# Gated delta-rule layer with causal convolution, windowed pooling and output projections

A Trainium2 kernel in raw Bass, and a series of changes to it. Each change is traced through the code, then its result is given.

Each compute engine runs `delta` once per head, fifteen times in a `Fori(1, NH)` loop and once more for `NH`, while the PE's `fill` slips in the following head's projection: 48 K-tiles in 12 weight pieces that the sync queue loads, ACT splits into `whi` and DVE into `wlo`. Inside a head, six levels build a triangular inverse in `xm`. The PE writes a product to `D0` and `D1`, ACT copies it to `p1`, the PE multiplies `p1` with `xm` into `D2` and `D3`, DVE merges the result under the `level` mask, and the PE transposes `xm` back into `D0` for ACT to copy to `ym`. Named semaphores with counts computed from the head and level numbers order the engines, and the `*_round` semaphores close a head. Later blocks form the output projections and the windowed pooling.

## The inputs

The reference program's inputs, by name, type and shape:

~~~text
x_prompt: float32 [1, 256, 2048]
x_sample: float32 [8, 8, 2048]
state_delta: float32 [1, 8, 32, 128, 128]
cache_conv: float32 [1, 8, 3, 8192]
cache_pool: float32 [1, 8, 15, 4096]
norm_w: float32 [2, 2048]
final_norm_w: float32 [2048]
delta_w_in: float32 [1, 2048, 12352]
delta_conv_w: float32 [1, 4, 8192]
delta_a_log: float32 [1, 32]
delta_dt_bias: float32 [1, 32]
delta_o_norm_w: float32 [1, 128]
delta_w_out: float32 [1, 4096, 2048]
pool_w_in: float32 [1, 2048, 8192]
pool_w_group: float32 [1, 4, 1024, 1024]
pool_scale: float32 [1, 4096]
pool_w_out: float32 [1, 4096, 2048]
~~~

## The kernel

This version passes the check below. Parts that the changes do not touch are left out, as marked.

~~~python
import concourse.bass as bass
from concourse import mybir
P = 128
NPT, NSEQ, SLEN = 256, 8, 8
T = NPT + NSEQ * SLEN
DM, DI = 2048, 4096
KT = DM // P
NH = DM // P
QKV = 2 * DM + DI
TAPS = 4
SW = SLEN + TAPS - 1
S_AT = NPT + TAPS - 1
CW = S_AT + NSEQ * SW
CV = CW - (TAPS - 1)
WINDOWS = (2, 4, 8, 16)
NG = len(WINDOWS)
PB = max(WINDOWS) - 1
PSW = SLEN + PB
PS_AT = PB + NPT
PW = PS_AT + NSEQ * PSW
EPS = 1e-6
NEG = -1e30
LEVELS = 7
S_LEVELS = 3
PK = 4
LEAD = 2
F32, F32R, U8 = mybir.dt.float32, mybir.dt.float32r, mybir.dt.uint8
ALU = mybir.AluOpType
ACT = mybir.ActivationFunctionType
HEADS = 4
OUT_A = HEADS + 12 * NH
POOL = OUT_A + 64
OUT_B = POOL + 40 * NG
J_POOL = 16
J_OUT_B = J_POOL + 12 * NG
V_SCALE, V_O = 3 * KT, 5 * KT
GC, NBETA, HBETA, NBE, EGC, DEC = (5 * k for k in range(6))
EGL = 30
def build(nc, x_prompt, x_sample, state_delta, cache_conv, cache_pool, norm_w, final_norm_w, delta_w_in,
          delta_conv_w, delta_a_log, delta_dt_bias, delta_o_norm_w, delta_w_out, pool_w_in, pool_w_group,
          pool_scale, pool_w_out, y_prompt, y_sample, new_sd_p, new_cc_p, new_cp_p, new_sd_s, new_cc_s, new_cp_s):
    def place(at, name, shape, dt=F32):
        size = 1 if dt == U8 else 4
        for n in shape:
            size *= n
        t = nc.alloc_sbuf_tensor_at(name, [P] + list(shape), dt, offset=at[0])
        at[0] += (size + 31) // 32 * 32
        return t
# ... lines 49 to 143 left out
    ps = nc.alloc_psum_tensor("ps", [P, 8, 512], F32)
    D0, D1, D2, D3 = (ps[:, n, :] for n in (4, 5, 6, 7))
    ht_dram = nc.dram_tensor("ht_save", (P, KT * T), F32, kind="Internal").ap()
    gc_dram = nc.dram_tensor("gc_rows", (NH * 5, P), F32, kind="Internal").ap()
    sems = {}
    def E(name):
        if name not in sems:
            sems[name] = nc.alloc_semaphore(name)
        return sems[name]
# ... lines 153 to 156 left out
    ENG = ("pe", "act", "dve", "pool")
    def rounds(eng, n):
        for e in ENG:
            eng.wait_ge(E(f"{e}_round"), n)
    def blocks(v, n):
        return v.rearrange("p (u c) -> p u c", u=n)
    def wide(v, n):
        return v.rearrange("p (u o) -> p u o", o=1).to_broadcast([P, n, P])
    def conv_strips(t, n0, n1, skip, take):
        v = t[:, n0:n1, S_AT:].rearrange("p n (b s) -> p n b s", s=SW)
        return v[:, :, :, skip:skip + take]
    def sample_cols(n0, n1):
        return silu[:, n0:n1, NPT:CV].rearrange("p n (b s) -> p n b s", s=SW)[:, :, :, TAPS - 1:]
    def toks(v):
        return v.rearrange("p n (b s) -> p n b s", s=SLEN)
    def pool_strips(t, skip, take):
        return t[:, :, PS_AT:].rearrange("p n (b s) -> p n b s", s=PSW)[:, :, :, skip:skip + take]
    def load(sp, n, slot, halves):
        if not (isinstance(n, int) and n < 4):
            sp.wait_ge(E("w_hi"), n - 3)
            sp.wait_ge(E("w_lo"), n - 3)
        for dst, src in halves:
            sp.dma_start(dst, src).then_inc(E(f"w_landed{slot}"), 16)
    def one_block(slot, w3, k0, c1):
        dst = wraw[:, slot, :].rearrange("p (k c) -> p k c", k=PK)
        return ((dst[:, 0:2, :], w3[:, k0:k0 + 2, bass.ds(c1, 256)]),
                (dst[:, 2:4, :], w3[:, k0 + 2:k0 + 4, bass.ds(c1, 256)]))
    def split_hi(act, n, slot, width=1024):
        act.wait_ge(E(f"w_landed{slot}"), (n - slot) * 8 + 32)
        if not (isinstance(n, int) and n < 4):
            act.wait_ge(E("w_used"), n - 3)
        nc.scalar.activation(whi[:, slot, 0:width], wraw[:, slot, 0:width], ACT.Copy).then_inc(E("w_hi"), 1)
    def split_lo(dve, n, slot, width=1024):
        dve.wait_ge(E("w_hi"), n + 1)
        nc.vector.tensor_tensor(wlo[:, slot, 0:width], wraw[:, slot, 0:width], whi[:, slot, 0:width].bitcast(F32),
                                ALU.subtract).then_inc(E("w_lo"), 1)
# ... lines 193 to 202 left out
    with nc.Block() as block:
        @block.sync
        def _(sp):
            def two_blocks(slot, k0, c1, c2):
                dst = wraw[:, slot, :].rearrange("p (k c) -> p k c", k=PK)
                return ((dst[:, :, 0:P], w_in[:, k0:k0 + PK, bass.ds(c1, P)]),
                        (dst[:, :, P:2 * P], w_in[:, k0:k0 + PK, bass.ds(c2, P)]))
# ... lines 210 to 225 left out
            def cache_rows(i):
                cc = cache_conv[0].rearrange("b r c -> (b r) c")
                for n0, n1, c0 in ((0, 1, i * P), (1, 2, i * P + DM), (2, 4, i * 256 + 2 * DM)):
                    sp.dma_start(cc_in[0:24, n0:n1, :].rearrange("p n c -> p (n c)"), cc[:, bass.ds(c0, (n1 - n0) * P)]
                                 ).then_inc(E("cc_landed"), 16)
            def head_piece(i, n, j):
                load(sp, n + j, j % 4, two_blocks(j, PK * j, i * P, i * P + DM) if j < 4 else
                     one_block(j % 4, w_in, PK * (j % 4), i * 256 + (2 * DM if j < 8 else QKV)))
            def decays(d):
                sp.dma_start(dec[:].rearrange("p u c -> p (u c)"),
                             gc_dram.rearrange("r c -> (r c)")[bass.ds(d * (5 * P), 5 * P)].partition_broadcast(P)
                             ).then_inc(E("dec_landed"), 16)
            def states_in(d):
                sd = state_delta[0].rearrange("b h d e -> d h b e")
                for v in range(2):
                    sp.dma_start(s_s[:, :, v, :], sd[:, bass.ds(d * 2 + v, 1), :, :].rearrange("d h b e -> d (h b) e")
                                 ).then_inc(E("state_landed"), 16)
# ... lines 243 to 251 left out
            def cache_store(i):
                sp.wait_ge(E("cc_out"), i + 1)
                s_rows, p_rows = new_cc_s[0].rearrange("b r c -> (b r) c"), new_cc_p[0, 0]
                for n0, n1, c0 in ((0, 1, i * P), (1, 2, i * P + DM), (2, 4, i * 256 + 2 * DM)):
                    v = cc_out[:, n0:n1, :].rearrange("p n c -> p (n c)")
                    sp.dma_start(s_rows[:, bass.ds(c0, (n1 - n0) * P)], v[0:24, :]).then_inc(E("cc_dma"), 16)
                    sp.dma_start(p_rows[:, bass.ds(c0, (n1 - n0) * P)], v[24:27, :]).then_inc(E("cc_dma"), 16)
# ... lines 259 to 306 left out
        def _(pool):
            gp = nc.gpsimd
            for t in (ident, mask_p, tri_p, blk_s):
                gp.memset(t[:], 0.0 if t in (ident, mask_p) else 1.0).then_inc(E("consts"), 1)
            gp.memset(ones[:], 1.0).then_inc(E("consts"), 1)
            gp.memset(minushalf[:], -0.5).then_inc(E("consts"), 1)
            gp.memset(lv[:], 1.0).then_inc(E("consts"), 1)
            gp.memset(seqmask[:], 1.0).then_inc(E("consts"), 1)
            pool.wait_ge(E("consts"), 8)
            def keep_where(out, in_, base, pattern, cm, fill, op=ALU.is_ge):
                return gp.affine_select(out=out, in_=in_, compare_op=op, fill=fill, base=base, pattern=pattern,
                                        channel_multiplier=cm)
            NB = P // SLEN
# ... lines 320 to 328 left out
            for h in range(2):
                gp.tensor_copy(shift[:, 64 * h:64 * h + 64], ident[:, 64:P]).then_inc(E("consts"), 1)
            pool.wait_ge(E("consts"), 16)
            for step, (base, pattern, cm) in enumerate(((0, [[-SLEN, NSEQ]], 1), (SLEN - 1, [[SLEN, NSEQ]], -1))):
                for h in range(2):
                    v = seqmask[64 * h:64 * h + 64, :]
                    keep_where(v, v, base, pattern, cm, 0.0).then_inc(E("consts"), 1)
                    pool.wait_ge(E("consts"), 16 + 2 * step + h + 1)
            for step in range(3):
# ... lines 338 to 343 left out
                    keep_where(v, v, base, pattern, cm, 0.0).then_inc(E("consts"), 1)
                pool.wait_ge(E("consts"), 20 + LEVELS * (step + 1))
            gp.tensor_copy(level[:], lv[:]).then_inc(E("c_all"), 1)
            pool.wait_ge(E("x_lo"), KT)
            pool.wait_ge(E("ht_saved"), 16)
            gp.memset(convin[:, :, 0:TAPS - 1], 0.0).then_inc(E("conv_zero"), 1)
            for e in ("pe", "act", "dve"):
                pool.wait_ge(E(f"{e}_round"), 1)
            gp.memset(ud_s[:], 0.0)
            gp.memset(p1[:], 0.0)
            gp.memset(small[:], 0.0).then_inc(E("pool_round"), 1)
            def delta(n):
                rounds(pool, n)
                pool.wait_ge(E("ident"), 1)
                for u in range(5):
                    last = gp.tensor_tensor(xm[:, u, :], ident[:], ones[:], ALU.mult)
                last.then_inc(E("x_init"), 1)
                pool.wait_ge(E("sum_sb"), n)
                gp.tensor_tensor(small[:, 8:14], small[:, 0:6], minushalf[:, 0:6], ALU.pow).then_inc(E("rnorm"), 1)
                pool.wait_ge(E("rnorm"), n)
                pool.wait_ge(E("cur"), n)
                gp.tensor_tensor(small[:, 16:20].rearrange("p (v c) -> p v c", v=2),
                                 small[:, 8:10].rearrange("p (o c) -> p o c", o=1).to_broadcast([P, 2, 2]),
                                 cur[:, EGC:EGC + 4].rearrange("p (v c) -> p v c", v=2), ALU.mult)
                gp.tensor_tensor(small[:, 20:21], small[:, 10:11], cur[:, EGC + 4:EGC + 5], ALU.mult).then_inc(E("rqe"), 1)
                pool.wait_ge(E("dec"), n)
                pool.wait_ge(E("qk_r"), n)
                for v in range(2):
                    gp.tensor_tensor(amat[:, 2 * v:2 * v + 2, :], qk_r[:, 0:2, :], dec[:, 2 * v:2 * v + 2, :], ALU.mult)
                gp.tensor_tensor(amat[:, 4, :], qk_r[:, 2, :], dec[:, 4, :], ALU.mult).then_inc(E("a_mat"), 1)
                pool.wait_ge(E("k_tok"), n)
                gp.tensor_tensor(k_m[:], k_tok[:, 2:3, :].to_broadcast([P, NSEQ, P]), wide(seqmask[:], NSEQ), ALU.mult
                                 ).then_inc(E("k_m"), 1)
                pool.wait_ge(E("ksqs_ps"), n)
                sv = s_s[:].rearrange("p b v c -> p (b v) c")
                gp.tensor_tensor(sv, sv, wide(cur[:, EGL + 4:EGL + 20], 16), ALU.mult).then_inc(E("s_scaled"), 1)
                pool.wait_ge(E("osum_sb"), n)
                gp.tensor_tensor(small[:, 32:37], small[:, 24:29], minushalf[:, 0:5], ALU.pow).then_inc(E("ro"), 1)
                pool.wait_ge(E("ro"), n)
                gp.tensor_tensor(small[:, 40:41], ones[:, 0:1], ones[:, 0:1], ALU.mult).then_inc(E("pool_round"), 1)
            with pool.Fori(1, NH) as i:
                delta(i)
            delta(NH)
        @block.scalar
        def _(act):
# ... lines 389 to 430 left out
            def loop_of(i):
                return not isinstance(i, int)
            def qk_evac(i, used):
                act.wait_ge(E("w_used"), used)
                if loop_of(i):
                    act.wait_ge(E("conv"), i * 16)
                sc.activation(convin[:, 0:2, TAPS - 1:S_AT], ps[:, 0:2, 0:NPT], ACT.Copy)
                sc.activation(conv_strips(convin, 0, 2, TAPS - 1, SLEN), toks(ps[:, 0:2, NPT:T]), ACT.Copy
                              ).then_inc(E("qk_evac"), 1)
            def v_evac(i, used):
                act.wait_ge(E("w_used"), used)
                if loop_of(i):
                    act.wait_ge(E("conv"), i * 16)
                sc.activation(convin[:, 2:4, TAPS - 1:S_AT], ps[:, 2:4, 0:NPT], ACT.Copy)
                sc.activation(conv_strips(convin, 2, 4, TAPS - 1, SLEN), toks(ps[:, 2:4, NPT:T]), ACT.Copy
                              ).then_inc(E("v_evac"), 1)
            def z_evac(i, used):
                act.wait_ge(E("w_used"), used)
                if loop_of(i):
                    act.wait_ge(E("gate"), i)
                sc.activation(zraw[:], ps[:, 0:2, 0:T], ACT.Copy).then_inc(E("z_evac"), 1)
            def cc_evac(i):
                if loop_of(i):
                    act.wait_ge(E("conv"), i * 16)
                act.wait_ge(E("cc_t"), i + 1)
                sc.activation(conv_strips(convin, 0, 4, 0, TAPS - 1),
                              D0[:, 384:480].rearrange("p (n b r) -> p n b r", n=4, b=NSEQ), ACT.Copy
                              ).then_inc(E("cc_evac"), 1)
            def cc_tail(i):
                if loop_of(i):
                    act.wait_ge(E("cc_o"), i)
                act.wait_ge(E("qk_evac"), i + 1)
                act.wait_ge(E("v_evac"), i + 1)
                sc.activation(tail[:, :, 0:24].rearrange("p n (b r) -> p n b r", b=NSEQ),
                              conv_strips(convin, 0, 4, SLEN, TAPS - 1), ACT.Copy)
                sc.activation(tail[:, :, 24:27], convin[:, :, NPT:NPT + 3], ACT.Copy).then_inc(E("tail"), 1)
            def cc_store(i):
                if loop_of(i):
                    act.wait_ge(E("cc_dma"), i * 96)
                act.wait_ge(E("cc_o"), i + 1)
                sc.activation(cc_out[0:27, :, :], blocks(D3[0:27, :], 4), ACT.Copy).then_inc(E("cc_out"), 1)
            def halves(v, k):
                return v.rearrange("p (j h b) -> p j h b", h=2, b=1 << k)[:, :, 1, :]
            def copy_units(dst, name, samples):
                last = sc.activation(dst[:, 0:4, :], blocks(D0, 4), ACT.Copy)
                if samples:
                    last = sc.activation(dst[:, 4, :], D1[:, 0:P], ACT.Copy)
                last.then_inc(E(name), 1)
            def decays(n):
                act.wait_ge(E("diff"), n)
                sc.activation(dec[:], dec[:], ACT.Exp).then_inc(E("dec"), 1)
            def delta(n, split, cached, next_decays):
# ... lines 483 to 489 left out
                for q in range(2):
                    sc.activation(samp[:, q, :].rearrange("p (o b s) -> p o b s", o=2, b=NSEQ),
                                  sample_cols(q, q + 1).to_broadcast([P, 2, NSEQ, SLEN]), ACT.Copy)
                sc.activation(samp[:, 2, :].rearrange("p (o b s) -> p o b s", o=2, b=NSEQ), sample_cols(2, 4), ACT.Copy
                              ).then_inc(E("samp"), 1)
                split(1)
                act.wait_ge(E("kv_ps"), n)
                for q, bank in ((1, D1), (0, D0)):
                    for u in range(3):
                        last = sc.activation(sq_tok[:, q, P * u:P * u + P], bank[:, P * u:P * u + P], ACT.Square,
# ... lines 500 to 508 left out
                sc.activation(kq_in[:, 1, :], samp[:, 0, 0:64], ACT.Copy).then_inc(E("k_t"), 1)
                split(3)
                act.wait_ge(E("xt"), (n - 1) * LEVELS + 1)
                copy_units(ym, "y", True)
                act.wait_ge(E("at_ps"), n)
                sc.activation(a_t[:, 0:4, :], blocks(D2, 4), ACT.Copy)
                sc.activation(a_t[:, 4, :], D3[:, 0:P], ACT.Copy).then_inc(E("a_t"), 1)
                for k in range(1, LEVELS):
                    act.wait_ge(E("lp"), (n - 1) * (LEVELS - 1) + k)
                    last = sc.activation(halves(p1[:, 0:4, :].rearrange("p u c -> p (u c)"), k), halves(D0, k), ACT.Copy)
                    if k < S_LEVELS:
                        last = sc.activation(halves(p1[:, 4, :], k), halves(D1[:, 0:P], k), ACT.Copy)
                    last.then_inc(E("p"), 1)
                    if k < 6:
                        split(3 + k)
                    act.wait_ge(E("xt"), (n - 1) * LEVELS + (k + 1))
                    copy_units(ym, "y", k < S_LEVELS)
                    if k == 4:
                        next_decays()
                    if k == 2:
                        act.wait_ge(E("ksqs_ps"), n)
                        sc.activation(ksqs[:], blocks(D3[:, 0:256], 2), ACT.Copy).then_inc(E("ksqs"), 1)
                act.wait_ge(E("u0_ps"), n)
                sc.activation(u_m[:], blocks(D1[:, 0:384], 3), ACT.Copy).then_inc(E("u0"), 1)
                act.wait_ge(E("s0_ps"), n)
                if loop_of(n):
                    act.wait_ge(E("delta_out"), n * 48 - 32)
                elif n > 1:
                    act.wait_ge(E("delta_out"), 48 * n - 32)
                sc.activation(s_p[:], blocks(D0[:, 0:256], 2), ACT.Copy).then_inc(E("s0"), 1)
                split(9)
                act.wait_ge(E("u1_ps"), n)
                sc.activation(u_m[:, 0:2, :], blocks(D2[:, 0:256], 2), ACT.Copy).then_inc(E("u1"), 1)
                split(10)
                act.wait_ge(E("o_all"), n)
                for u in range(5):
                    sc.activation(p1[:, u, :], o_m[:, u, :], ACT.Square, accum_out=small[:, 48 + u:49 + u]
                                  ).then_inc(E("osq"), 1)
                split(11)
                act.wait_ge(E("osq"), n * 5)
                sc.activation(small[:, 60:61], ones[:, 0:1], ACT.Copy).then_inc(E("act_round"), 1)
            act.wait_ge(E("x_lo"), KT)
            act.wait_ge(E("ht_saved"), 16)
# ... lines 552 to 561 left out
            z_evac(0, HEADS + 12)
            act.wait_ge(E("t_exp"), 1)
            decays(1)
            sc.activation(small[:, 61:62], ones[:, 0:1], ACT.Copy).then_inc(E("act_round"), 1)
            with act.Fori(1, NH) as i:
                def split(j, i=i):
                    split_hi(act, i * 12 + (HEADS + LEAD + j), (LEAD + j) % 4)
                    if j == 3:
                        qk_evac(i, i * 12 + (HEADS + 4))
                    if j == 7:
                        v_evac(i, i * 12 + (HEADS + 8))
                        cc_tail(i)
                    if j == 9:
                        cc_store(i)
                delta(i, split, lambda i=i: cc_evac(i), lambda i=i: decays(i + 1))
                z_evac(i, i * 12 + (HEADS + 12))
            delta(NH, lambda j: None, lambda: None, lambda: None)
        @block.vector
        def _(dve):
# ... lines 581 to 604 left out
            def low_x(k):
                dve.wait_ge(E("x_hi"), k + 1)
                v.tensor_tensor(xlo[:, k, :], sq[:, k % 4, :], xhi[:, k, :].bitcast(F32), ALU.subtract
                                ).then_inc(E("x_lo"), 1)
# ... lines 609 to 680 left out
            def conv_weights(i):
                v.tensor_copy(cwcur[:], convw[:, bass.ds(i, 1), :, :].rearrange("p h q t -> p (h q) t"))
                v.tensor_copy(gc_next[:], table[:, bass.ds(i, 1), GC:GC + 5].rearrange("p h c -> p (h c)")
                              ).then_inc(E("next"), 1)
            def conv(i, half, j):
                done = i * 16 + 8 * half
                if j == 0:
                    dve.wait_ge(E("next"), i + 1)
                    dve.wait_ge(E("cc_evac"), i + 1)
                    dve.wait_ge(E("v_evac" if half else "qk_evac"), i + 1)
                    dve.wait_ge(E("conv_zero"), 1)
                for q in range(2 * half, 2 * half + 2):
# ... lines 693 to 699 left out
            def decay_exponents(i):
                dve.wait_ge(E("dec_landed"), i * 16 + 16)
                for u in range(5):
                    last = v.scalar_tensor_tensor(dec[:, u, :], dec[:, u, :], gc_next[:, u:u + 1],
                                                  mask_p[:] if u < 4 else mask_s[:], ALU.add, ALU.add)
                last.then_inc(E("diff"), 1)
            def delta(n, d, split, conv_next, weights_next, decays_next):
# ... lines 707 to 731 left out
                for u in range(5):
                    last = v.scalar_tensor_tensor(lmat[:, u, :], D0[:, P * (u % 2 if u < 4 else 2):P * (u % 2 if u < 4 else 2) + P],
                                                  cur[:, NBETA + u:NBETA + u + 1], dec[:, u, :], ALU.mult, ALU.mult)
                last.then_inc(E("l_mat"), 1)
# ... lines 736 to 739 left out
                dve.wait_ge(E("l_mat"), n)
                v.copy_predicated(xm[:], level[:, 0:1, :].to_broadcast([P, 5, P]), lmat[:]).then_inc(E("x"), 1)
                split(3)
                for k in range(1, LEVELS):
                    dve.wait_ge(E("c_all"), 1)
                    dve.wait_ge(E(f"lx{k}"), n)
                    last = v.copy_predicated(xm[:, 0:4, :], level[:, k:k + 1, :].to_broadcast([P, 4, P]), blocks(D2, 4))
                    if k < S_LEVELS:
                        last = v.copy_predicated(xm[:, 4, :], level[:, k, :], D3[:, 0:P])
                    last.then_inc(E("x"), 1)
                    if k < 6:
                        split(3 + k)
                    if k == 3:
                        decays_next()
                    if k >= 3:
                        conv_next(0, k - 3)
                    if k == 4:
                        dve.wait_ge(E("ksqs_t"), n)
                        dve.wait_ge(E("rqe"), n)
                        v.scalar_tensor_tensor(vb[:, 4, :], D3[:, 256:384], cur[:, NBE + 4:NBE + 5], vb[:, 4, :], ALU.mult, ALU.add
                                               ).then_inc(E("r4"), 1)
                        v.tensor_scalar(o_m[:, 4, :], D3[:, 384:512], small[:, 20:21], None, ALU.mult).then_inc(E("o4"), 1)
                    if k >= 5:
                        conv_next(1, k - 5)
                dve.wait_ge(E("u0"), n)
                v.tensor_tensor(ud[:], u_m[:, 0:2, :], wide(cur[:, DEC:DEC + 4:2], 2), ALU.mult).then_inc(E("ud0"), 1)
                for q in range(2):
                    r = slice(64 * q, 64 * q + 64)
                    last = v.tensor_scalar(ud_s[r, q, :], u_m[r, 2, :], cur[r, DEC + 4:DEC + 5], None, ALU.mult)
                last.then_inc(E("ud_s"), 1)
                dve.wait_ge(E("au0_ps"), n)
                dve.wait_ge(E("o4"), n)
                v.tensor_copy(o_m[:, 0:4:2, :], blocks(D2[:, 0:256], 2))
                v.tensor_tensor(o_m[:, 4, :], D2[:, 256:384], o_m[:, 4, :], ALU.add).then_inc(E("o_c0"), 1)
                dve.wait_ge(E("ksqs1"), n)
                for q in range(2):
                    u = 2 * q + 1
                    last = v.scalar_tensor_tensor(vb[:, u, :], D1[:, P * q:P * q + P], cur[:, NBE + u:NBE + u + 1], vb[:, u, :],
                                                  ALU.mult, ALU.add)
                last.then_inc(E("r1"), 1)
                for q in range(2):
                    last = v.tensor_scalar(o_m[:, 2 * q + 1, :], D1[:, 256 + P * q:384 + P * q], small[:, 17 + 2 * q:18 + 2 * q],
                                           None, ALU.mult)
                last.then_inc(E("o1"), 1)
                split(9)
                dve.wait_ge(E("u1"), n)
                dve.wait_ge(E("s0_ps"), n)
                v.tensor_tensor(ud[:], u_m[:, 0:2, :], wide(cur[:, DEC + 1:DEC + 5:2], 2), ALU.mult).then_inc(E("ud1"), 1)
                dve.wait_ge(E("au1_ps"), n)
                dve.wait_ge(E("o1"), n)
                v.tensor_tensor(o_m[:, 1:4:2, :], blocks(D0[:, 0:256], 2), o_m[:, 1:4:2, :], ALU.add).then_inc(E("o_all"), 1)
                dve.wait_ge(E("s1_ps"), n)
                for q in range(2):
                    last = v.scalar_tensor_tensor(s_p[:, q, :], s_p[:, q, :], cur[:, EGL + 2 + q:EGL + 3 + q],
                                                  D1[:, P * q:P * q + P], ALU.mult, ALU.add)
                last.then_inc(E("sp_final"), 1)
                def states(q):
                    dve.wait_ge(E("ss_ps"), (n - 1) * 4 + (q + 1))
                    w = s_s[:, 2 * q:2 * q + 2, :, :].rearrange("p b v c -> p (b v c)")
                    v.tensor_tensor(w, (D2, D3)[q % 2], w, ALU.add).then_inc(E("ss_sum"), 1)
                dve.wait_ge(E("s_scaled"), n)
                states(0)
                states(1)
                dve.wait_ge(E("osq"), n * 5)
                v.tensor_scalar(small[:, 24:29], small[:, 48:53], 1.0 / P, EPS, ALU.mult, ALU.add).then_inc(E("osum_sb"), 1)
                conv_next(1, 2)
                states(2)
                states(3)
                split(10)
                dve.wait_ge(E("ro"), n)
                v.tensor_tensor(o_m[:], o_m[:], wide(small[:, 32:37], 5), ALU.mult).then_inc(E("on"), 1)
                split(11)
                conv_next(1, 3)
                dve.wait_ge(E("ot_ps"), n)
                b = branch[:, bass.ds(d * 2, 2), :]
                v.scalar_tensor_tensor(b[:, :, 0:NPT], blocks(D0, 2), vecs[:, V_O:V_O + 1], gate[:, :, 0:NPT], ALU.mult, ALU.mult)
                v.scalar_tensor_tensor(b[:, :, NPT:T], blocks(D1[:, 0:P], 2), vecs[:, V_O:V_O + 1], gate[:, :, NPT:T],
                                       ALU.mult, ALU.mult).then_inc(E("dve_round"), 1)
            for j in range(8, 12 + LEAD):
                split_lo(dve, HEADS + j, j % 4)
            dve.wait_ge(E("table"), 1)
# ... lines 821 to 831 left out
        def _(pe):
            mm = nc.tensor.matmul
            tr = nc.tensor.transpose
            def one(out, lhsT, rhs):
                return mm(out, lhsT, rhs, start=True, stop=True)
            pe.wait_ge(E("ident"), 1)
            pe.wait_ge(E("x_in"), 48)
            for k in range(KT):
                if k >= 4:
                    pe.wait_ge(E("odd_tiles" if k % 2 else "even_tiles"), (k - 4) // 2 + 1)
                b = ps[:, 4 + k % 4, :]
                tr(b[:, 0:P], xtok[:, 0, P * k:P * k + P], ident[:])
# ... lines 844 to 851 left out
                if k >= 3:
                    q = k - 3
                    pe.wait_ge(E("sq_odd" if q % 2 else "sq_even"), q // 2 + 1)
                    pe.wait_ge(E("consts"), 8)
                    mm(ps[:, 0, 0:T], ones[:], sq[:, q % 4, :], start=q == 0, stop=False).then_inc(E("sq_used"), 1)
            for q in range(KT - 3, KT):
                pe.wait_ge(E("sq_odd" if q % 2 else "sq_even"), q // 2 + 1)
                mm(ps[:, 0, 0:T], ones[:], sq[:, q % 4, :], start=False, stop=q == KT - 1).then_inc(E("sq_used"), 1)
            for k in range(KT):
# ... lines 861 to 877 left out
            def project(i, at, count):
                for p in range(at, at + count):
                    job, k = p // KT, p % KT
                    n = i * 12 + (HEADS + p // PK)
                    if k == 0 and not isinstance(i, int):
                        pe.wait_ge(E(("z_evac", "v_evac", "qk_evac")[job]), i if job < 2 else i + 1)
                    if k == 0 and isinstance(i, int) and job == 2:
                        pe.wait_ge(E("qk_evac"), 1)
# ... lines 886 to 890 left out
            def cache_in(i):
                for q in range(4):
                    last = tr(D0[:, 384 + 24 * q:408 + 24 * q], cc_in[0:24, q, :], ident[0:24, 0:24])
                last.then_inc(E("cc_t"), 1)
            def cache_out(i):
                pe.wait_ge(E("tail"), i + 1)
                pe.wait_ge(E("ident"), 1)
                for q in range(4):
                    last = tr(D3[0:27, P * q:P * q + P], tail[:, q, :], ident[:])
                last.then_inc(E("cc_o"), 1)
            pe.wait_ge(E("gtail"), 1)
            pe.wait_ge(E("consts"), 16)
            one(D1[:, 0:64], shift[:], gtail[:]).then_inc(E("g_pe"), 1)
            project(0, 0, 16)
            pe.wait_ge(E("gg"), 1)
            for q in range(3):
                one(D2[:, 32 * q:32 * q + 32], (tri_p if q < 2 else tri_s)[:], gg[:, q, :])
            for q in range(3):
                one(D2[:, 96 + 32 * q:128 + 32 * q], (ones if q < 2 else blk_s)[:], gg[:, q, :])
            one(D3[:, 0:256], ones[0:64, :], gsb[0:64, :, :].rearrange("p b h -> p (b h)")).then_inc(E("g_pe"), 1)
            project(0, 16, 8)
            pe.wait_ge(E("gct"), 1)
# ... lines 913 to 921 left out
            pe.wait_ge(E("cc_out"), 1)
            one(D2[:, 0:1], ident[:], ones[:, 0:1]).then_inc(E("pe_round"), 1)
            def delta(n, fill, cached_landed, cached_in, cached_out, cached_gone):
                fill(10)
# ... lines 926 to 943 left out
                last.then_inc(E("kn_ps"), 1)
                fill(1)
                pe.wait_ge(E("k_t"), n)
                pe.wait_ge(E("sum_sb"), n)
                for u in range(3):
                    last = one(D0[:, P * u:P * u + P], k_t[:, u, :], k_t[:, u, :])
                last.then_inc(E("kk_ps"), 1)
                pe.wait_ge(E("vb"), n)
                for u in range(3):
                    q = silu[:, 0, P * u:P * u + P] if u < 2 else samp[:, 0, :]
                    last = one(D1[:, P * u:P * u + P], q, k_t[:, u, :])
                last.then_inc(E("qk_ps"), 1)
                fill(3)
                def units(dst0, dst1, lhs, rhs, name, samples):
                    for u in range(5 if samples else 4):
                        o = dst0[:, P * u:P * u + P] if u < 4 else dst1[:, 0:P]
                        last = one(o, lhs[:, u, :], rhs[:, u, :])
                    last.then_inc(E(name), 1)
                def upper(v, k):
                    return v.rearrange("p (j h b) -> p j h b", h=2, b=1 << k)[:, :, 1, :]
                def turned(dst0, dst1, src, name, samples):
                    for u in range(5 if samples else 4):
                        o = dst0[:, P * u:P * u + P] if u < 4 else dst1[:, 0:P]
                        last = tr(o, src[:, u, :], ident[:])
                    last.then_inc(E(name), 1)
                pe.wait_ge(E("x"), (n - 1) * LEVELS + 1)
                turned(D0, D1, xm, "xt", True)
                fill(1)
                pe.wait_ge(E("a_mat"), n)
                turned(D2, D3, amat, "at_ps", True)
                for k in range(1, LEVELS):
                    s = k < S_LEVELS
                    pe.wait_ge(E("y"), (n - 1) * LEVELS + k)
                    for u in range(5 if s else 4):
                        o = D0[:, P * u:P * u + P] if u < 4 else D1[:, 0:P]
                        last = one(upper(o, k), lmat[:, u, :], upper(ym[:, u, :], k))
                    last.then_inc(E("lp"), 1)
                    fill(1)
                    pe.wait_ge(E("p"), (n - 1) * (LEVELS - 1) + k)
                    if k == 1:
                        pe.wait_ge(E("a_t"), n)
                    units(D2, D3, p1, xm, f"lx{k}", s)
                    fill(2 if k == 1 else 1)
                    pe.wait_ge(E("x"), (n - 1) * LEVELS + (k + 1))
                    turned(D0, D1, xm, "xt", s)
                    if k == 2:
                        pe.wait_ge(E("state_landed"), n * 32)
                        pe.wait_ge(E("x"), (n - 1) * LEVELS + 3)
                        for b in range(NSEQ):
                            if b in (3, 6):
                                fill(1)
                            for q in range(2):
                                o = D3[:, 0:256].rearrange("p (m v b s) -> p m v b s", m=2, v=2, b=NSEQ)[:, :, q, b, :]
                                last = one(o, s_s[:, b, q, :], kq_in[:, :, SLEN * b:SLEN * b + SLEN])
                        last.then_inc(E("ksqs_ps"), 1)
                    if k == 3:
                        pe.wait_ge(E("ksqs"), n)
                        for q in range(2):
                            last = tr(D3[:, 256 + P * q:384 + P * q], ksqs[:, q, :], ident[:])
                        last.then_inc(E("ksqs_t"), 1)
                    fill(1)
                pe.wait_ge(E("y"), n * LEVELS)
                pe.wait_ge(E("r4"), n)
                for q, u in enumerate((0, 2, 4)):
                    last = one(D1[:, P * q:P * q + P], ym[:, u, :], vb[:, u, :])
                last.then_inc(E("u0_ps"), 1)
                fill(1)
                pe.wait_ge(E("u0"), n)
                for q, u in enumerate((0, 2, 4)):
                    last = one(D2[:, P * q:P * q + P], a_t[:, u, :], u_m[:, q, :])
                last.then_inc(E("au0_ps"), 1)
                pe.wait_ge(E("ud0"), n)
                one(D0[:, 0:256], k_tok[:, 0, :], ud[:].rearrange("p v c -> p (v c)")).then_inc(E("s0_ps"), 1)
                fill(1)
                pe.wait_ge(E("s0"), n)
                sp2 = s_p[:].rearrange("p v c -> p (v c)")
                one(D1[:, 0:256], k_t[:, 1, :], sp2)
                one(D1[:, 256:512], silu[:, 0, P:2 * P], sp2).then_inc(E("ksqs1"), 1)
                cached_out()
                fill(1)
# ... lines 1024 to 1027 left out
                last.then_inc(E("u1_ps"), 1)
                fill(1)
                pe.wait_ge(E("u1"), n)
                for q, u in enumerate((1, 3)):
                    last = one(D0[:, P * q:P * q + P], a_t[:, u, :], u_m[:, q, :])
                last.then_inc(E("au1_ps"), 1)
                pe.wait_ge(E("ud1"), n)
                pe.wait_ge(E("o1"), n)
                one(D1[:, 0:256], k_tok[:, 1, :], ud[:].rearrange("p v c -> p (v c)")).then_inc(E("s1_ps"), 1)
                pe.wait_ge(E("k_m"), n)
                pe.wait_ge(E("ud_s"), n)
                for q in range(4):
                    if q >= 2:
                        if q == 2:
                            fill(1)
                        pe.wait_ge(E("ss_sum"), (n - 1) * 4 + (q - 1))
                    bank = (D2, D3)[q % 2]
                    if q == 1:
                        cached_gone()
                    for b in range(2):
                        last = one(bank[:, 256 * b:256 * b + 256], k_m[:, 2 * q + b, :], ud_s[:].rearrange("p v c -> p (v c)"))
                    last.then_inc(E("ss_ps"), 1)
                fill(2)
                pe.wait_ge(E("on"), n)
                pe.wait_ge(E("sp_final"), n)
                turned(D0, D1, o_m, "ot_ps", True)
                one(D2[:, 0:1], ident[:], ones[:, 0:1]).then_inc(E("pe_round"), 1)
                fill(None)
            def beside(i):
                at = [0]
                def fill(count):
                    count = 48 - at[0] if count is None else count
                    project(i, at[0], count)
                    at[0] += count
                return fill
            with pe.Fori(1, NH) as i:
                fill = beside(i)
                def cached_landed(i=i):
                    pe.wait_ge(E("cc_landed"), i * 48 + 48)
                def cached_in(i=i):
                    cache_in(i)
                def cached_out(i=i):
                    pe.wait_ge(E("cc_evac"), i + 1)
                    cache_out(i)
                def cached_gone(i=i):
                    pe.wait_ge(E("cc_out"), i + 1)
                delta(i, fill, cached_landed, cached_in, cached_out, cached_gone)
            delta(NH, lambda count: None, lambda: None, lambda: None, lambda: None, lambda: None)
    def norm_act(act, r, tiles):
        act.wait_ge(E("ms"), r + 1)
        nc.scalar.activation(rb2[:], rb2[:], ACT.Sqrt).then_inc(E("rms"), 1)
        for k in range(tiles):
            act.wait_ge(E("xnorm"), KT * r + k + 1)
            nc.scalar.activation(xhi[:, k, :], xn[:, k % 4, :], ACT.Copy).then_inc(E("x_hi"), 1)
    def norm_scale(dve, r):
        dve.wait_ge(E("ssum"), 10 * r)
        nc.vector.tensor_scalar(rb2[:], D0[:, 0:T], 1.0 / DM, EPS, ALU.mult, ALU.add).then_inc(E("ms"), 1)
        dve.wait_ge(E("rms"), r + 1)
        nc.vector.reciprocal(rb2[:], rb2[:]).then_inc(E("rinv"), 1)
        dve.wait_ge(E("rinv"), r + 1)
    def norm_tile(dve, r, k):
        nc.vector.scalar_tensor_tensor(xn[:, k % 4, :], ht[:, k, :], vecs[:, KT * r + k:KT * r + k + 1], rb2[:],
                                       ALU.mult, ALU.mult).then_inc(E("xnorm"), 1)
    def output_projection(first, w3, job0, r):
        last_phase = r == 2
        split_base = 8 * (r - 1)
        with nc.Block() as block:
# ... lines 1095 to 1120 left out
            def _(pool):
                nc.gpsimd.memset(sqp[:, 1, :, :], 0.0).then_inc(E("sqp"), 1)
# ... lines 1123 to 1132 left out
                    def splits(j, count, half=half):
                        for pc in range(count):
                            split_hi(act, j * 4 + (first + 32 * half + LEAD + pc), (LEAD + pc) % 4)
                    def square(i, jb):
                        act.wait_ge(E(f"free{jb}"), i + (job0 + 8) // 2 + 2)
                        act.wait_ge(E("ssum"), i * 2 + (10 * (r - 1) + jb + 1))
                        sc.activation(sqp[:, jb, :, :], ht[:, bass.ds(i * 4 + 2 * jb, 2), :], ACT.Square).then_inc(E("sqp"), 1)
# ... lines 1140 to 1192 left out
            def _(pe):
                mm = nc.tensor.matmul
                def add_squares(jb, i, stop=False):
                    pe.wait_ge(E("sqp"), i * 2 + (9 * (r - 1) + 1 + jb))
                    mm(D0[:, 0:T], ones[:], sqp[:, 1 - jb, 0, :], start=False, stop=False)
                    mm(D0[:, 0:T], ones[:], sqp[:, 1 - jb, 1, :], start=False, stop=stop).then_inc(E("ssum"), 1)
                pe.wait_ge(E("sqp"), 9 * (r - 1) + 1)
                mm(D0[:, 0:T], ones[:], sqp[:, 1, 0, :], start=True, stop=False).then_inc(E("ssum"), 1)
                for half in range(2):
                    with pe.Fori(0, 4) as i:
# ... lines 1203 to 1224 left out
    with nc.Block() as block:
        def z_cols(gi, t):
            return t * 256 + (1024 * gi + DI)
        @block.sync
        def _(sp):
            sp.dma_start(new_cp_s[0, :, 0:PB - SLEN, :], cache_pool[0, :, SLEN:PB, :]).then_inc(E("cp_dma"), 16)
            cp = cache_pool[0].rearrange("b r c -> (b r) c")
            for gi in range(NG):
                base = POOL + 40 * gi
                wg = pool_w_group[0, gi].rearrange("(k p) c -> p k c", p=P)
                def cached_and_z(t):
                    sp.wait_ge(E("cp_t"), t + (4 * gi + 1))
                    sp.dma_start(cp_in[0:NSEQ * PB, :], cp[:, bass.ds(t * 256 + 1024 * gi, 256)]).then_inc(E("cp_landed"), 16)
                    for pc in range(4):
                        load(sp, t * 8 + (base + 4 + pc), pc, one_block(pc, pw_in, PK * pc, z_cols(gi, t)))
# ... lines 1240 to 1250 left out
        def _(pool):
            gp = nc.gpsimd
            gp.memset(ubuf[:, :, 0:PB], 0.0).then_inc(E("pool_zero"), 1)
            for gi, win in enumerate(WINDOWS):
                for t in range(PB):
                    gp.memset(rcount[:, gi, t:t + 1], 1.0 / min(t + 1, win))
            gp.memset(rcount[:, :, PB:PB + 1], 1.0).then_inc(E("rcount"), 1)
        @block.scalar
        def _(act):
# ... lines 1260 to 1265 left out
                def split(t, q):
                    split_hi(act, t * 8 + (base + LEAD + q), (LEAD + q) % 4)
# ... lines 1268 to 1319 left out
                def split(t, q):
                    split_lo(dve, t * 8 + (base + LEAD + q), (LEAD + q) % 4)
                def sums_before(k):
                    return k * (k + 1) // 2 * 4
# ... lines 1324 to 1417 left out
_INS = ("x_prompt", "x_sample", "state_delta", "cache_conv", "cache_pool", "norm_w", "final_norm_w", "delta_w_in",
        "delta_conv_w", "delta_a_log", "delta_dt_bias", "delta_o_norm_w", "delta_w_out", "pool_w_in", "pool_w_group",
        "pool_scale", "pool_w_out")
_OUTS = ((1, NPT, DM), (NSEQ, SLEN, DM), (1, 1, 2 * NH, P, P), (1, 1, TAPS - 1, QKV), (1, 1, PB, DI),
         (1, NSEQ, 2 * NH, P, P), (1, NSEQ, TAPS - 1, QKV), (1, NSEQ, PB, DI))
def kernel(**inputs):
# ... lines 1424 to 1429 left out
    for name in _INS:
        a = _np.ascontiguousarray(inputs[name])
        arrays[f"in_{name}_dram"] = a
        args.append(nc.dram_tensor(f"in_{name}_dram", a.shape, _mybir.dt.from_np(a.dtype), kind="ExternalInput").ap())
    for i, shape in enumerate(_OUTS):
        args.append(nc.dram_tensor(f"out_{i}_dram", shape, _mybir.dt.float32, kind="ExternalOutput").ap())
# ... lines 1436 to 1439 left out
~~~

## The check

Each version is built for the chip and then run in the instruction-level simulator with its race detector on. The run must end, and the outputs must be finite and agree with the reference within bounds. A version can fail by a data race (a PSUM bank conflict among them), a semaphore race, a deadlock, NaN or inf, wrong values, a read of memory that it has not written, or a refusal by the build. The simulator fills memory that was never written with NaN and refuses most reads of bytes that still belong to an earlier tile.

## Change 1, to the kernel above

~~~diff
--- before.py
+++ after.py
@@ -350,7 +350,6 @@
             for e in ("pe", "act", "dve"):
                 pool.wait_ge(E(f"{e}_round"), 1)
             gp.memset(ud_s[:], 0.0)
-            gp.memset(p1[:], 0.0)
             gp.memset(small[:], 0.0).then_inc(E("pool_round"), 1)
             def delta(n):
                 rounds(pool, n)
@@ -523,8 +522,6 @@
                         split(3 + k)
                     act.wait_ge(E("xt"), (n - 1) * LEVELS + (k + 1))
                     copy_units(ym, "y", k < S_LEVELS)
-                    if k == 4:
-                        next_decays()
                     if k == 2:
                         act.wait_ge(E("ksqs_ps"), n)
                         sc.activation(ksqs[:], blocks(D3[:, 0:256], 2), ACT.Copy).then_inc(E("ksqs"), 1)
@@ -539,6 +536,7 @@
                 split(9)
                 act.wait_ge(E("u1_ps"), n)
                 sc.activation(u_m[:, 0:2, :], blocks(D2[:, 0:256], 2), ACT.Copy).then_inc(E("u1"), 1)
+                next_decays()
                 split(10)
                 act.wait_ge(E("o_all"), n)
                 for u in range(5):
@@ -568,7 +566,7 @@
                     split_hi(act, i * 12 + (HEADS + LEAD + j), (LEAD + j) % 4)
                     if j == 3:
                         qk_evac(i, i * 12 + (HEADS + 4))
-                    if j == 7:
+                    if j == 8:
                         v_evac(i, i * 12 + (HEADS + 8))
                         cc_tail(i)
                     if j == 9:
@@ -749,8 +747,6 @@
                     last.then_inc(E("x"), 1)
                     if k < 6:
                         split(3 + k)
-                    if k == 3:
-                        decays_next()
                     if k >= 3:
                         conv_next(0, k - 3)
                     if k == 4:
@@ -759,8 +755,6 @@
                         v.scalar_tensor_tensor(vb[:, 4, :], D3[:, 256:384], cur[:, NBE + 4:NBE + 5], vb[:, 4, :], ALU.mult, ALU.add
                                                ).then_inc(E("r4"), 1)
                         v.tensor_scalar(o_m[:, 4, :], D3[:, 384:512], small[:, 20:21], None, ALU.mult).then_inc(E("o4"), 1)
-                    if k >= 5:
-                        conv_next(1, k - 5)
                 dve.wait_ge(E("u0"), n)
                 v.tensor_tensor(ud[:], u_m[:, 0:2, :], wide(cur[:, DEC:DEC + 4:2], 2), ALU.mult).then_inc(E("ud0"), 1)
                 for q in range(2):
@@ -771,6 +765,7 @@
                 dve.wait_ge(E("o4"), n)
                 v.tensor_copy(o_m[:, 0:4:2, :], blocks(D2[:, 0:256], 2))
                 v.tensor_tensor(o_m[:, 4, :], D2[:, 256:384], o_m[:, 4, :], ALU.add).then_inc(E("o_c0"), 1)
+                split(9)
                 dve.wait_ge(E("ksqs1"), n)
                 for q in range(2):
                     u = 2 * q + 1
@@ -781,13 +776,14 @@
                     last = v.tensor_scalar(o_m[:, 2 * q + 1, :], D1[:, 256 + P * q:384 + P * q], small[:, 17 + 2 * q:18 + 2 * q],
                                            None, ALU.mult)
                 last.then_inc(E("o1"), 1)
-                split(9)
+                decays_next()
                 dve.wait_ge(E("u1"), n)
                 dve.wait_ge(E("s0_ps"), n)
                 v.tensor_tensor(ud[:], u_m[:, 0:2, :], wide(cur[:, DEC + 1:DEC + 5:2], 2), ALU.mult).then_inc(E("ud1"), 1)
                 dve.wait_ge(E("au1_ps"), n)
                 dve.wait_ge(E("o1"), n)
                 v.tensor_tensor(o_m[:, 1:4:2, :], blocks(D0[:, 0:256], 2), o_m[:, 1:4:2, :], ALU.add).then_inc(E("o_all"), 1)
+                conv_next(1, 0)
                 dve.wait_ge(E("s1_ps"), n)
                 for q in range(2):
                     last = v.scalar_tensor_tensor(s_p[:, q, :], s_p[:, q, :], cur[:, EGL + 2 + q:EGL + 3 + q],
@@ -802,12 +798,13 @@
                 states(1)
                 dve.wait_ge(E("osq"), n * 5)
                 v.tensor_scalar(small[:, 24:29], small[:, 48:53], 1.0 / P, EPS, ALU.mult, ALU.add).then_inc(E("osum_sb"), 1)
-                conv_next(1, 2)
+                conv_next(1, 1)
                 states(2)
                 states(3)
                 split(10)
                 dve.wait_ge(E("ro"), n)
                 v.tensor_tensor(o_m[:], o_m[:], wide(small[:, 32:37], 5), ALU.mult).then_inc(E("on"), 1)
+                conv_next(1, 2)
                 split(11)
                 conv_next(1, 3)
                 dve.wait_ge(E("ot_ps"), n)
@@ -990,7 +987,7 @@
                         pe.wait_ge(E("state_landed"), n * 32)
                         pe.wait_ge(E("x"), (n - 1) * LEVELS + 3)
                         for b in range(NSEQ):
-                            if b in (3, 6):
+                            if b == NSEQ // 2:
                                 fill(1)
                             for q in range(2):
                                 o = D3[:, 0:256].rearrange("p (m v b s) -> p m v b s", m=2, v=2, b=NSEQ)[:, :, q, b, :]
@@ -1047,7 +1044,7 @@
                     for b in range(2):
                         last = one(bank[:, 256 * b:256 * b + 256], k_m[:, 2 * q + b, :], ud_s[:].rearrange("p v c -> p (v c)"))
                     last.then_inc(E("ss_ps"), 1)
-                fill(2)
+                fill(3)
                 pe.wait_ge(E("on"), n)
                 pe.wait_ge(E("sp_final"), n)
                 turned(D0, D1, o_m, "ot_ps", True)
~~~

The change drops the `p1` memset, moves `decays_next`, `next_decays`, `v_evac`, `cc_tail`, `split(9)` and the second-half `conv_next` calls later or earlier, and shifts one `fill`. Two things are to be checked: whether every `p1` column that `units` reads in the first head has been written, and whether ACT's wait on `diff` and DVE's wait on `w_hi` can always be met.

At head 1 and `k = 1`, ACT writes `halves(p1[:, 0:4, :].rearrange("p u c -> p (u c)"), k)`. With `b=1 << k` equal to 2 and index 1 on `h`, that is columns 2, 3, 6, 7 and so on, 64 of each unit's 128. The writer of whole units, `sc.activation(p1[:, u, :], o_m[:, u, :], ACT.Square`, stands behind the wait on `o_all`, later in the head. After `p`, the PE issues `units(D2, D3, p1, xm, f"lx{k}", s)`, whose `lhs[:, u, :]` takes all 128 columns. Columns 0, 1, 4, 5 and so on were covered by `gp.memset(p1[:], 0.0)`, which the diff deletes. The first `lx1` matmul reads bytes that `p1` never wrote, and the check refuses that.

A chip would not be harmed. Column r of `p1` makes only row r of `D2` or `D3`, and in the kernel above those columns hold squares from head 2 on, so `level` already excludes such rows.

The waits can be met: `decays_next()` precedes DVE's wait on `u1`, and ACT's `split(9)` needs no DVE signal later than `ud0`, which comes before DVE's.

Verdict: it reads memory that it has not written, or goes out of bounds.

Result: the version read memory that it had not written, or went out of bounds.

~~~text
RuntimeError: Attempt to read data for sbuf tensor p1_83 (id: 40) accessed memory that's potentially conflicting with
  - sq_99 (line 46, 
~~~

## Change 2, to the kernel above

~~~diff
--- before.py
+++ after.py
@@ -469,8 +469,6 @@
                     act.wait_ge(E("cc_dma"), i * 96)
                 act.wait_ge(E("cc_o"), i + 1)
                 sc.activation(cc_out[0:27, :, :], blocks(D3[0:27, :], 4), ACT.Copy).then_inc(E("cc_out"), 1)
-            def halves(v, k):
-                return v.rearrange("p (j h b) -> p j h b", h=2, b=1 << k)[:, :, 1, :]
             def copy_units(dst, name, samples):
                 last = sc.activation(dst[:, 0:4, :], blocks(D0, 4), ACT.Copy)
                 if samples:
@@ -515,16 +513,11 @@
                 sc.activation(a_t[:, 4, :], D3[:, 0:P], ACT.Copy).then_inc(E("a_t"), 1)
                 for k in range(1, LEVELS):
                     act.wait_ge(E("lp"), (n - 1) * (LEVELS - 1) + k)
-                    last = sc.activation(halves(p1[:, 0:4, :].rearrange("p u c -> p (u c)"), k), halves(D0, k), ACT.Copy)
-                    if k < S_LEVELS:
-                        last = sc.activation(halves(p1[:, 4, :], k), halves(D1[:, 0:P], k), ACT.Copy)
-                    last.then_inc(E("p"), 1)
+                    copy_units(p1, "p", k < S_LEVELS)
                     if k < 6:
                         split(3 + k)
                     act.wait_ge(E("xt"), (n - 1) * LEVELS + (k + 1))
                     copy_units(ym, "y", k < S_LEVELS)
-                    if k == 4:
-                        next_decays()
                     if k == 2:
                         act.wait_ge(E("ksqs_ps"), n)
                         sc.activation(ksqs[:], blocks(D3[:, 0:256], 2), ACT.Copy).then_inc(E("ksqs"), 1)
@@ -539,6 +532,7 @@
                 split(9)
                 act.wait_ge(E("u1_ps"), n)
                 sc.activation(u_m[:, 0:2, :], blocks(D2[:, 0:256], 2), ACT.Copy).then_inc(E("u1"), 1)
+                next_decays()
                 split(10)
                 act.wait_ge(E("o_all"), n)
                 for u in range(5):
~~~

ACT now copies all of `D0` into `p1` at each level, and all of `D1[:, 0:P]` in levels 1 and 2, instead of the upper halves, and `next_decays` moves after the `u1` copy. Two things are to be checked: whether the `D0` and `D1` columns that the PE's `upper` skips hold written values which `level` keeps out of `xm`, and whether the later Exp on `dec` precedes every reader of the next head's decays.

At level k the PE's first product writes only `upper(o, k)`, the columns whose bit k is set. The others hold the transposes that `turned` wrote just before: all of `D0`, and `D1[:, 0:P]` ahead of levels 1 and 2, the only levels where `copy_units` takes `D1` into `p1`. By the Trainium skill's PSUM page, a start flag clears bits and leaves unwritten bytes readable. ACT has waited for `xt` and `lp`, and the PE rewrites `D0` only after `p`.

Column r of `p1` makes only row r of `D2` or `D3`. In the kernel above, from head 2 on the uncopied columns hold the squares of `ACT.Square` or an earlier level's product, so its `xm` can be right only if `level` selects no row with bit k clear. The mask is unchanged.

`next_decays()` waits for `diff`, which DVE raises at level 3. Pool reads `dec` behind `pool.wait_ge(E("dec"), n)`. DVE forms the next `lmat` after this head's `dve.wait_ge(E("osq"), n * 5)`, and those increments follow the Exp on ACT's queue, strict FIFO by the same page. Every reader gets finished decays.

Verdict: it passes the check.

Result: the version passed the check.

## Change 3, on top of change 2

~~~diff
--- before.py
+++ after.py
@@ -562,7 +562,7 @@
                     split_hi(act, i * 12 + (HEADS + LEAD + j), (LEAD + j) % 4)
                     if j == 3:
                         qk_evac(i, i * 12 + (HEADS + 4))
-                    if j == 7:
+                    if j == 8:
                         v_evac(i, i * 12 + (HEADS + 8))
                         cc_tail(i)
                     if j == 9:
@@ -743,8 +743,6 @@
                     last.then_inc(E("x"), 1)
                     if k < 6:
                         split(3 + k)
-                    if k == 3:
-                        decays_next()
                     if k >= 3:
                         conv_next(0, k - 3)
                     if k == 4:
@@ -753,8 +751,6 @@
                         v.scalar_tensor_tensor(vb[:, 4, :], D3[:, 256:384], cur[:, NBE + 4:NBE + 5], vb[:, 4, :], ALU.mult, ALU.add
                                                ).then_inc(E("r4"), 1)
                         v.tensor_scalar(o_m[:, 4, :], D3[:, 384:512], small[:, 20:21], None, ALU.mult).then_inc(E("o4"), 1)
-                    if k >= 5:
-                        conv_next(1, k - 5)
                 dve.wait_ge(E("u0"), n)
                 v.tensor_tensor(ud[:], u_m[:, 0:2, :], wide(cur[:, DEC:DEC + 4:2], 2), ALU.mult).then_inc(E("ud0"), 1)
                 for q in range(2):
@@ -765,6 +761,7 @@
                 dve.wait_ge(E("o4"), n)
                 v.tensor_copy(o_m[:, 0:4:2, :], blocks(D2[:, 0:256], 2))
                 v.tensor_tensor(o_m[:, 4, :], D2[:, 256:384], o_m[:, 4, :], ALU.add).then_inc(E("o_c0"), 1)
+                split(9)
                 dve.wait_ge(E("ksqs1"), n)
                 for q in range(2):
                     u = 2 * q + 1
@@ -775,13 +772,14 @@
                     last = v.tensor_scalar(o_m[:, 2 * q + 1, :], D1[:, 256 + P * q:384 + P * q], small[:, 17 + 2 * q:18 + 2 * q],
                                            None, ALU.mult)
                 last.then_inc(E("o1"), 1)
-                split(9)
+                decays_next()
                 dve.wait_ge(E("u1"), n)
                 dve.wait_ge(E("s0_ps"), n)
                 v.tensor_tensor(ud[:], u_m[:, 0:2, :], wide(cur[:, DEC + 1:DEC + 5:2], 2), ALU.mult).then_inc(E("ud1"), 1)
                 dve.wait_ge(E("au1_ps"), n)
                 dve.wait_ge(E("o1"), n)
                 v.tensor_tensor(o_m[:, 1:4:2, :], blocks(D0[:, 0:256], 2), o_m[:, 1:4:2, :], ALU.add).then_inc(E("o_all"), 1)
+                conv_next(1, 0)
                 dve.wait_ge(E("s1_ps"), n)
                 for q in range(2):
                     last = v.scalar_tensor_tensor(s_p[:, q, :], s_p[:, q, :], cur[:, EGL + 2 + q:EGL + 3 + q],
@@ -796,12 +794,13 @@
                 states(1)
                 dve.wait_ge(E("osq"), n * 5)
                 v.tensor_scalar(small[:, 24:29], small[:, 48:53], 1.0 / P, EPS, ALU.mult, ALU.add).then_inc(E("osum_sb"), 1)
-                conv_next(1, 2)
+                conv_next(1, 1)
                 states(2)
                 states(3)
                 split(10)
                 dve.wait_ge(E("ro"), n)
                 v.tensor_tensor(o_m[:], o_m[:], wide(small[:, 32:37], 5), ALU.mult).then_inc(E("on"), 1)
+                conv_next(1, 2)
                 split(11)
                 conv_next(1, 3)
                 dve.wait_ge(E("ot_ps"), n)
@@ -984,7 +983,7 @@
                         pe.wait_ge(E("state_landed"), n * 32)
                         pe.wait_ge(E("x"), (n - 1) * LEVELS + 3)
                         for b in range(NSEQ):
-                            if b in (3, 6):
+                            if b == NSEQ // 2:
                                 fill(1)
                             for q in range(2):
                                 o = D3[:, 0:256].rearrange("p (m v b s) -> p m v b s", m=2, v=2, b=NSEQ)[:, :, q, b, :]
@@ -1041,7 +1040,7 @@
                     for b in range(2):
                         last = one(bank[:, 256 * b:256 * b + 256], k_m[:, 2 * q + b, :], ud_s[:].rearrange("p v c -> p (v c)"))
                     last.then_inc(E("ss_ps"), 1)
-                fill(2)
+                fill(3)
                 pe.wait_ge(E("on"), n)
                 pe.wait_ge(E("sp_final"), n)
                 turned(D0, D1, o_m, "ot_ps", True)
~~~

The change moves `v_evac` and `cc_tail` to `split(8)`, DVE's `split(9)` before the `ksqs1` wait, `decays_next` and second-half `conv_next` calls later, and one `fill` later. Two things are to be checked: whether the PE can bring `w_used` to the count `v_evac` awaits before needing ACT again, and whether ACT raises `w_hi` for `split(9)` without needing anything DVE signals after it.

In level 5 ACT raises `p`, then `split(8)` reaches `v_evac`, which waits for `w_used` at `i * 12 + (HEADS + 8)`: eight pieces of `PK = 4`, 32 tiles. The PE next needs ACT at level 6's `y`. Its printed fills before that are 10, 1, 3 and 1, then 4, 4, 3, 3 and 3 in levels 1 to 5, which make 32. Piece 7 was split by `split(5)` in level 2, and DVE raises level 5's `x` before its own `split(8)`. The count is reached.

DVE's `split(9)` wants `w_hi` for piece n = i * 12 + 15. ACT calls `split_hi` right after the `s0` copy, ahead of `cc_store`. That copy needs `s0_ps`, hence `ud0`, which DVE signals before the new place. `split_hi` waits for `w_used` at i * 12 + 12, the count `v_evac` has passed, and `load` wants `w_lo` at the same number, while DVE's `split(8)` brought it to i * 12 + 15.

`decays_next()` precedes DVE's wait on `u1`, so ACT's `diff` is met. `conv_next(1, 0)` needs `v_evac`, raised in level 5.

Verdict: it passes the check.

Result: the version passed the check.

## Change 4, on top of change 3

~~~diff
--- before.py
+++ after.py
@@ -469,6 +469,8 @@
                     act.wait_ge(E("cc_dma"), i * 96)
                 act.wait_ge(E("cc_o"), i + 1)
                 sc.activation(cc_out[0:27, :, :], blocks(D3[0:27, :], 4), ACT.Copy).then_inc(E("cc_out"), 1)
+            def halves(v, k):
+                return v.rearrange("p (j h b) -> p j h b", h=2, b=1 << k)[:, :, 1, :]
             def copy_units(dst, name, samples):
                 last = sc.activation(dst[:, 0:4, :], blocks(D0, 4), ACT.Copy)
                 if samples:
@@ -513,7 +515,10 @@
                 sc.activation(a_t[:, 4, :], D3[:, 0:P], ACT.Copy).then_inc(E("a_t"), 1)
                 for k in range(1, LEVELS):
                     act.wait_ge(E("lp"), (n - 1) * (LEVELS - 1) + k)
-                    copy_units(p1, "p", k < S_LEVELS)
+                    last = sc.activation(halves(p1[:, 0:4, :].rearrange("p u c -> p (u c)"), k), halves(D0, k), ACT.Copy)
+                    if k < S_LEVELS:
+                        last = sc.activation(halves(p1[:, 4, :], k), halves(D1[:, 0:P], k), ACT.Copy)
+                    last.then_inc(E("p"), 1)
                     if k < 6:
                         split(3 + k)
                     act.wait_ge(E("xt"), (n - 1) * LEVELS + (k + 1))
~~~

ACT goes back to copying only the upper half-blocks of `D0` and `D1` into `p1` at each level, through a restored `halves`. Two things are to be checked: whether every `p1` column that `units` reads has been written before the first head's first level, and whether the `level` masks keep the `D2` and `D3` rows made from the uncopied `p1` columns out of `xm`.

`gp.memset(p1[:], 0.0)` writes all five units of 128 columns, and the memset of `small` behind it raises `pool_round`, for which Pool itself waits in `rounds(pool, n)` before it can raise `a_mat`. A Pool instruction completes when all eight cores are done, and a core starts the next one when it has finished its share of the last, as the Trainium skill's GPSIMD page says. The PE waits for `a_mat` before the level loop, and ACT's first write to `p1` waits for `lp`, so both follow the memset. At level 1 `halves` overwrites 64 columns of each unit and the other 64 hold zeros. Later they hold zeros, earlier products or the squares of `ACT.Square`. `units` reads only written columns.

`halves` and `upper` use the same `b=1 << k`, so the copied columns carry the product. Column r makes only row r of `D2` or `D3`, so the uncopied ones make the rows with bit k clear. The version it starts from puts transposes of `xm`, which Pool starts from `ident`, into those columns, and its `xm` stays right only because `level` selects none of these rows. The mask is the same here.

Verdict: it passes the check.

Result: the version passed the check.
